# Transformer stack with gated, linear and hybrid attention mixers and feed-forward blocks

A Trainium2 kernel in Tile, and a series of changes to it. Each change is traced through the code, then its result is given.

The kernel runs 512 tokens of width 1024 through feed-forward blocks and three kinds of mixer, with most operands split into a high and a low `F32R` part so that `mm3` keeps precision with three matmuls. Projections load weights through `load` and `piece`, accumulate into `ps` banks and hand them to an evacuation function. Work that should come later is pushed by `after` onto a heap keyed by an estimated clock `clk`; each `mm` and `tr` adds its cost to `clk`, and `tick`, `ensure` and `flush` pop the entry with the smallest due time. In `hybrid_mixer`, `attend` pipelines scores, probabilities and values, and after every turn `fill` traces 1.2 µs of the generator `rest`, which holds the compression branch and the convolution branch. Tile derives every semaphore from the order in which the instructions are traced, and gives slots per tag.

## The kernel

This version passes the check below. Parts that the changes do not touch are left out, as marked.

~~~python
from contextlib import ExitStack
import heapq
import math
from itertools import chain
import concourse.bass as bass
import concourse.tile as tile
from concourse import mybir
F32 = mybir.dt.float32
F32R = mybir.dt.float32r
I32 = mybir.dt.int32
AF = mybir.ActivationFunctionType
ALU = mybir.AluOpType
AX = mybir.AxisListType
S = 512
D = 1024
NT = 4
KB = 8
FF = 2816
FB = 22
EPS = 1e-6
def rows(ap, n):
    return bass.AP(tensor=ap.tensor, offset=ap.offset, ap=[[0, 128], [1, n]])
HALF = [slice(0, 512), slice(512, 1024)]
def tok(t):
    return slice(t * 128, t * 128 + 128)
class Core:
    def __init__(self, ctx, tc):
        self.tc, self.nc = tc, tc.nc
        pool = lambda name, **k: ctx.enter_context(tc.tile_pool(name=name, **k))
# ... lines 30 to 38 left out
        self.mhalf = self.const.tile([128, 1], F32, name="mhalf")
        self.nc.vector.memset(self.mhalf, -0.5)
        self.x = [self.res.tile([128, D], F32, name=f"x{t}") for t in range(NT)]
        self.clk, self.seq, self.queue, self.inside = 0.0, 0, [], False
    def after(self, us, fn, tag=None):
        self.seq += 1
        heapq.heappush(self.queue, (self.clk + us, self.seq, tag, fn))
    def pop(self):
        fn = heapq.heappop(self.queue)[3]
        was, self.inside = self.inside, True
        fn()
        self.inside = was
    def tick(self):
        while not self.inside and self.queue and self.queue[0][0] <= self.clk:
            self.pop()
    def ensure(self, tag):
        while any(e[2] == tag for e in self.queue):
            self.pop()
    def flush(self):
        while self.queue:
            self.pop()
    def mm(self, out, a, b, start, stop, us=None, loose=False):
        r = self.nc.tensor.matmul(out, a, b, start=start, stop=stop, skip_group_check=loose)
        n = 1
        for d in b.shape[1:]:
            n *= d
        self.clk += us if us is not None else max(n, 128) * 0.42e-3
        self.tick()
        return r
    def tr(self, out, src):
        self.clk += 0.213
        self.nc.tensor.transpose(out, src, self.ident)
        self.tick()
    def mm3(self, out, a, b, start, stop):
        self.mm(out, a[0], b[0], start, False)
        self.mm(out, a[0], b[1], False, False)
        return self.mm(out, a[1], b[0], False, stop)
    def bank(self, shape=(128, 512)):
        return self.psum.tile(list(shape), F32, name="ps")
    def big(self, shape, dtype=F32, name="big"):
        return self.arena.tile(list(shape), dtype, name=name, tag="big", bufs=4)
    def mid(self, shape, dtype=F32, name="mid"):
        return self.arena.tile(list(shape), dtype, name=name, tag="mid", bufs=7)
    def small(self, n, name="sm"):
        return self.arena.tile([128, n], F32, name=name, tag="sm", bufs=1)
    def load(self, ap, shape):
        raw = self.wraw.tile(list(shape), F32, name="raw")
        self.nc.sync.dma_start(raw, ap)
        return raw
    def split_to(self, hi, lo, src):
        self.nc.scalar.copy(hi, src)
        self.nc.vector.tensor_sub(lo, src, hi.bitcast(F32))
    def piece(self, src):
        hi = self.wsp.tile(list(src.shape), F32R, name="wh")
        lo = self.wsp.tile(list(src.shape), F32R, name="wl")
        self.split_to(hi, lo, src)
        return hi, lo
    def rstd(self, ss, n, w, k=1.0):
        nc = self.nc
        r = self.tiny.tile([128, w], F32, name="rstd")
        nc.vector.tensor_scalar(r, ss, 1.0 / (n * k * k), EPS / (k * k), op0=ALU.mult, op1=ALU.add)
        nc.gpsimd.tensor_tensor(r, r, self.mhalf.to_broadcast([128, w]), op=ALU.pow)
        return r
    def new_xt(self):
        self.xh = self.big([128, KB, S], F32R, "xth")
        self.xl = self.big([128, KB, S], F32R, "xtl")
    def put_x(self, t, b, ps):
        dst = (slice(None), slice(4 * b, 4 * b + 4), tok(t))
        self.split_to(self.xh[dst], self.xl[dst], ps)
    def inv(self, ss, eps):
        nc = self.nc
        m = self.tiny.tile([128, 1], F32, name="rstd")
        nc.vector.tensor_scalar(m, ss[:, 0:1], ss[:, 1:2], eps, op0=ALU.add, op1=ALU.add)
        nc.gpsimd.tensor_tensor(m, m, self.mhalf, op=ALU.pow)
        return m
    def norm_in(self, t, g, wait, put, acc=None):
        nc = self.nc
        x = self.x[t]
        acc = acc or [self.bank() for _ in range(2)]
        xp = self.tmp.tile([128, D], F32, name="xn")
        ss = self.tiny.tile([128, 2], F32, name="ss2")
# ... lines 120 to 124 left out
        dg = self.diag.tile([128, 128], F32, name="dg")
        self.normed = nc.vector.tensor_scalar(dg, self.ident, r, None, op0=ALU.mult).ins
        def pe():
            for b in range(2):
                ps = self.bank((128, 4, 128))
                for j in range(4):
                    self.mm(ps[:, j], xp[:, tok(4 * b + j)], dg, True, True, us=0.213)
                put(t, b, ps)
        self.after(wait, pe, ("xt", t))
    def new_forms(self):
        self.sums = []
        self.raw4 = self.big([128, 4, 4, 256], F32, "raw4")
        self.forms = {}
        for n in ("11", "12", "22", "s1", "s2", "s3", "s4"):
            f = self.mid([128, 2, 4, 256], F32R, "f" + n)
            self.forms[n] = f[:, 0], f[:, 1]
# ... lines 141 to 144 left out
        def form(n, src):
            self.split_to(self.forms[n][0][:, :, c], self.forms[n][1][:, :, c], src)
# ... lines 147 to 165 left out
    def need_x(self, *ts):
        for t in ts:
            self.ensure(("xt", t))
    def outproj(self, wd, n, part, late, finish, order=None):
        acc = [[self.bank() for _ in range(2)] for _ in range(NT)]
        hs, ws, raw = [], [], None
        def step(t, k):
            for b in range(2):
                self.mm3(acc[t][b], (hs[k][0][:, tok(t)], hs[k][1][:, tok(t)]), ws[k][b], k == 0, k == n - 1)
# ... lines 175 to 184 left out
        for t in range(NT):
            for k in range(n - late, n):
                step(t, k)
            finish(t, acc[t])
    def proj_tok(self, w, c0, n, evac, tok_outer=False):
        ws = []
        for q in range(2):
            raw = self.load(w[q * 512:q * 512 + 512, c0:c0 + n].rearrange("(k p) c -> p k c", p=128), (128, 4, n))
            ws += [self.piece(raw[:, r]) for r in range(4)]
        def step(ps, t, k):
            self.mm3(ps[:, :n], (self.xh[:, k, tok(t)], self.xl[:, k, tok(t)]), ws[k], k == 0, k == KB - 1)
        if tok_outer:
            for t in range(NT):
                self.need_x(t)
                ps = self.bank()
                for k in range(KB):
                    step(ps, t, k)
                    yield
                evac(t, ps)
        else:
            self.need_x(*range(NT))
            ps = [self.bank() for _ in range(NT)]
            for k in range(KB):
                for t in range(NT):
                    step(ps[t], t, k)
                    yield
            for t in range(NT):
                evac(t, ps[t])
    def proj_feat(self, w, c0, n, evac):
        self.need_x(*range(NT))
        raw = self.load(w[:, c0:c0 + n].rearrange("(k p) c -> p k c", p=128), (128, KB, n))
        w2 = [self.piece(raw[:, 4 * q:4 * q + 4]) for q in range(2)]
        ps = self.bank()
        for k in range(KB):
            self.mm3(ps[:n], [w[:, k % 4] for w in w2[k // 4]], (self.xh[:, k], self.xl[:, k]), k == 0, k == KB - 1)
            yield
        evac(ps)
    def ffn(self, wg, wu, wd, finish, conv=None, late=4):
# ... lines 223 to 228 left out
        X = self.forms
        def hp(p):
            return h3[p // 4][:, 2 * (p % 4):2 * (p % 4) + 2]
        def weights(w, p):
# ... lines 233 to 239 left out
            nc.gpsimd.tensor_sub(b21, b11, b21)
            def rest():
                for i, src in ((6, b11), (7, b12), (3, b22)):
                    r[i] = self.piece(src)
            return r, b21, rest
        def prod(bank, c0, form, w, start):
            f = X[form]
            out = bank[:, c0:c0 + 256]
            for k in range(4):
                a, b = (w[0][:, k], w[1][:, k]), (f[0][:, k], f[1][:, k])
                self.mm(out, a[0], b[0], start and k == 0, False, loose=True)
                self.mm(out, a[0], b[1], False, False, loose=True)
                self.mm(out, a[1], b[0], False, k == 3, loose=True)
        todo = [(w, n, p) for p in range(FB // 2) for n, w in ((0, wg), (1, wu))]
        live, ahead = {}, 2
        def quad(d, j, e):
            return d[:, j].rearrange("p (a e c) -> p a e c", a=2, e=2)[:, :, e]
        def half(bank, e):
            return bank[:, 256 * e:256 * e + 256].rearrange("p (a c) -> p a c", a=2)
# ... lines 259 to 268 left out
        def second(m):
            s = live[m]
            s.w[4] = self.piece(s.b21)
            prod(s.c, 256, "22", s.w[4], True)
# ... lines 273 to 285 left out
        def last(m):
# ... lines 287 to 295 left out
            else:
                c = self.tmp.tile([128, 2, S], F32, name="xn")
# ... lines 298 to 322 left out
        def part(f):
            q = jit[f // 2 % 2][:, f % 2]
            self.split_to(q[:, 0], q[:, 1], h3[f // 8][:, f % 8])
            return q[:, 0], q[:, 1]
        self.outproj(wd, FB, part, late, finish)
    def stack_q(self, q2, t, pt):
        nc = self.nc
        for e in range(2):
            src = pt[e * 64:e * 64 + 64]
            nc.scalar.copy(q2[0:64, e::2, tok(t)], src)
            nc.vector.tensor_sub(q2[64:128, e::2, tok(t)], src, q2[0:64, e::2, tok(t)].bitcast(F32))
    def attend(self, units, mask8, srings, prings, depth=3, fill=None, share=0.0):
        nc = self.nc
        ns, np_ = len(srings), len(prings)
        def scores(m, u):
            n = max(256, (u.i + 1) * 128)
            ps = self.bank()
            self.mm(ps[:, :n], u.q, u.kh[:, :n], True, False)
            self.mm(ps[:, :n], u.q, u.kl[:, :n], False, True)
            s = srings[m % ns]
            nm = self.tiny.tile([128, 1], F32, name="nm")
            den = self.tiny.tile([128, 1], F32, name="den")
            m0 = 384 - 128 * u.i
            nc.vector.tensor_tensor_reduce(out=s[:, :n], in0=ps[:, :n], in1=mask8[:, m0:m0 + n], scale=-0.125,
                                           scalar=3e38, op0=ALU.add, op1=ALU.min, accum_out=nm)
            nc.scalar.activation(s[:, :n], s[:, :n], AF.Exp, bias=nm, scale=-1.0, accum_out=den)
            rec = self.tiny.tile([128, 1], F32, name="rec")
            nc.vector.reciprocal(rec, den)
            dg = self.diag.tile([128, 128], F32, name="dg")
            if u.gate is None:
                nc.gpsimd.tensor_scalar(dg, self.ident, rec, None, op0=ALU.mult)
            else:
                nc.gpsimd.tensor_scalar(dg, self.ident, rec, u.gate, op0=ALU.mult, op1=ALU.mult)
            return lambda: probs(m, u, s, dg)
        def probs(m, u, s, dg):
            pt = self.bank()
            for j in range(u.i + 1):
                self.mm(pt[:, tok(j)], s[:, tok(j)], dg, True, True, us=0.213)
            hi, lo = prings[m % np_]
            n = (u.i + 1) * 128
            self.split_to(hi[:, :n], lo[:, :n], pt[:, :n])
            return lambda: values(u, hi, lo)
        def values(u, hi, lo):
            po = u.out()
            dst = po.tile[:64, tok(u.i)]
            with ExitStack() as st:
                if po.last is not None:
                    st.enter_context(self.tc.issue_after(po.last.ins))
                for j in range(u.i + 1):
                    vh, vl = u.v(j)
                    self.mm(dst, vh, hi[:, tok(j)], u.start and j == 0, False, us=0.056)
                    self.mm(dst, vh, lo[:, tok(j)], False, False, us=0.056)
                    po.last = self.mm(dst, vl, hi[:, tok(j)], False, u.stop and j == u.i, us=0.056)
            if u.done is not None:
                u.done()
        s1, s2 = [], []
        def turn():
            if s1:
                s2.append(s1.pop(0)())
            if len(s2) > 1 or not s1:
                s2.pop(0)()
            if fill is not None:
                fill(share)
        for m, u in enumerate(units):
            if u.before is not None:
                u.before()
            s1.append(scores(m, u))
            if len(s1) >= depth:
                turn()
        while s1 or s2:
            turn()
class Finish:
    def __init__(self, k, post=None, scale=1.0, pre=None, out=None, forms=False):
        self.k, self.post, self.scale, self.pre, self.out, self.forms = k, post, scale, pre, out, forms
        self.fresh, self.mix = True, None
    def start(self):
        self.buf = self.k.big([128, 2, D], F32, "gains")
        for e, g in enumerate((self.post, self.pre)):
            if g is not None:
                self.k.nc.sync.dma_start(self.buf[:, e], rows(g, D))
    def __call__(self, t, acc):
# ... lines 404 to 413 left out
        else:
            post = self.buf[:, 0]
            sq = k.tmp.tile([128, D], F32, name="xn")
            ss = k.tiny.tile([128, 2], F32, name="ss2")
# ... lines 418 to 434 left out
    def __init__(self, tile):
        self.tile, self.last = tile, None
class Unit:
    def __init__(self, **k):
        self.gate = self.done = self.before = None
        self.start = self.stop = True
        self.__dict__.update(k)
def go(gen):
    for _ in gen:
        pass
def even_mixer(k, p, late, finish):
# ... lines 446 to 463 left out
    def ev_v(t, ps):
        g = k.tmp.tile([128, 512], F32, name="xn")
        nc.scalar.activation(g, ps, AF.Gelu)
        st = k.tiny.tile([128, 6], F32, name="st")
        mv = k.tiny.tile([128, 2], F32, name="mv")
# ... lines 469 to 487 left out
        def pe():
            pt = k.bank()
            for t in range(NT):
                k.tr(pt[:, tok(t)], ug[:, t, tok(f)])
            nc.scalar.copy(aT[:, f], pt)
# ... lines 493 to 497 left out
    def qk_norm(ps, g, dst):
        p3 = ps.rearrange("p (h c) -> p h c", h=8)
        sq = k.tmp.tile([128, 512], F32, name="xn")
        nc.scalar.activation(sq, ps, AF.Square)
        ss = k.tiny.tile([128, 8], F32, name="ss8")
# ... lines 503 to 506 left out
    def ev_q(t, ps):
        qn = k.tmp.tile([128, 8, 64], F32, name="xn")
        qk_norm(ps, gq, qn)
        def pe():
            pt = k.bank((128, 4, 128))
            for j in range(4):
                k.tr(pt[:, j], qn[:, 2 * j:2 * j + 2])
            k.stack_q(q2, t, pt)
        k.after(4, pe, "q")
# ... lines 516 to 526 left out
    def keys(h):
        kd = k.tmp.tile([128, NT, 2, 64], F32, name="xn")
        nc.gpsimd.tensor_copy(kd, kn[:, :, h].unsqueeze(2).to_broadcast([128, NT, 2, 64]))
        def pe():
            pk = k.bank()
            for t in range(NT):
                k.tr(pk[:, tok(t)], kd[:, t])
            k.split_to(khr[:, h % 4], klr[:, h % 4], pk)
        return pe
    units, kf = [], {}
    for h in range(8):
        po = Bank(None)
        def out(po=po):
            if po.tile is None:
                po.tile = k.bank()
            return po
        def done(po=po, h=h):
            b = (h % 2) * 64
            nc.scalar.copy(oT[b:b + 64, h // 2], po.tile[:64])
# ... lines 546 to 558 left out
    def part(f):
        hh, hl = hs[:, f % 4], hs[:, 4 + f % 4]
        k.split_to(hh, hl, aT[:, f] if f < 4 else oT[:, f - 4])
        return hh, hl
    k.outproj(p["w_out"], 8, part, late, finish)
def gla_mixer(k, p, late, finish):
    nc, tc = k.nc, k.tc
    SC = 128 ** -0.5
    v = k.big([128, NT, D], F32, "v")
    wa = k.tmp.tile([16, 512], F32, name="xn")
# ... lines 569 to 573 left out
    def ev_v(t, ps, c):
        nc.scalar.copy(v[:, t, c:c + 512], ps)
# ... lines 576 to 578 left out
    ga = k.tmp.tile([16, S], F32, name="xn")
    def ev_ga(ps):
        nc.scalar.copy(ga, ps[:16])
        k.after(2, log_a, "ga")
# ... lines 583 to 605 left out
    def exps(h):
        bh = b[:, h].rearrange("p (t c) -> p t c", t=NT)
        d = k.tmp.tile([128, NT, 128], F32, name="xn")
        d2 = k.tmp.tile([128, NT, 128], F32, name="xn")
# ... lines 610 to 618 left out
    def ev_q(ps, h):
        d, d2, f, bh = e[h]
        p3 = ps.rearrange("p (t c) -> p t c", t=NT)
        q3 = qt[:, h].rearrange("p (t c) -> p t c", t=NT)
        nc.vector.scalar_tensor_tensor(q3, p3, SC, d, op0=ALU.mult, op1=ALU.mult)
        nc.vector.scalar_tensor_tensor(bh, p3, SC, bh, op0=ALU.mult, op1=ALU.mult)
        k.split_to(qsh[:, h], qsl[:, h], b[:, h])
    def ev_k(ps, h):
        d, d2, f, bh = e[h]
        p3 = ps.rearrange("p (t c) -> p t c", t=NT)
        nc.vector.tensor_mul(kt[:, h].rearrange("p (t c) -> p t c", t=NT), p3, d2)
        nc.vector.tensor_mul(ks[:, h].rearrange("p (t c) -> p t c", t=NT), p3, f)
# ... lines 631 to 636 left out
    for c in range(2):
        go(k.proj_tok(p["w_in"], 2048 + 512 * c, 512, lambda t, ps: nc.scalar.activation(r[c][:, t], ps, AF.Silu)))
    k.flush()
    H = k.big([128, KB * S], F32R, "H")
    L = k.big([128, KB * S], F32R, "L")
# ... lines 642 to 644 left out
    nc.sync.dma_start(low, p["low"])
    cut = lambda c, n: (H[:, c:c + n], L[:, c:c + n])
    def scores(t):
        ps = k.bank((128, 4, 128))
        for h in range(4):
            k.mm(ps[:, h], kt[:, h, tok(t)], qt[:, h, tok(t)], True, True, us=0.22)
        am = k.tmp.tile([128, 4, 128], F32, name="xn")
        nc.gpsimd.memset(am, 0.0)
        nc.vector.copy_predicated(am, low.bitcast(I32).unsqueeze(1).to_broadcast([128, 4, 128]), ps)
        k.split_to(*[a.rearrange("p (h c) -> p h c", h=4) for a in cut(3072 + 512 * (t % 2), 512)], am)
    def keys(t):
        ps = k.bank()
        for h in range(4):
            k.tr(ps[:, tok(h)], ks[:, h, tok(t)])
        k.split_to(*cut(1024 + 512 * (t % 2), 512), ps)
    def vals(t):
        k.split_to(*cut(0, 1024), v[:, t])
    def update(t):
        for g in range(2):
            ps = k.bank((128, 2, 256))
            for h in (2 * g, 2 * g + 1):
                c = 1024 + 512 * (t % 2) + 128 * h
                k.mm3(ps[:, h - 2 * g], cut(c, 128), cut(256 * h, 256), True, True)
                if t == 0:
                    nc.vector.tensor_copy(st[:, h], ps[:, h - 2 * g])
                else:
                    nc.vector.scalar_tensor_tensor(st[:, h], st[:, h], dec[:, h, t:t + 1], ps[:, h - 2 * g],
                                                   op0=ALU.mult, op1=ALU.add)
    def outs(t):
        for g in range(2):
            ps = k.bank((128, 2, 256))
            for h in (2 * g, 2 * g + 1):
# ... lines 677 to 679 left out
                if t:
                    k.mm3(o, (qsh[:, h, tok(t)], qsl[:, h, tok(t)]), cut(2048 + 256 * h, 256), False, True)
            y = k.tmp.tile([128, 2, 256], F32, name="xn")
            ss = k.tiny.tile([128, 2], F32, name="ss2")
# ... lines 684 to 692 left out
    def turn(t):
        if not out:
            oh = k.big([128, KB, S], F32R, "oh")
            out["h"] = [oh[:, 0:4], oh[:, 4:8]]
            out["l"] = k.big([128, KB, S], F32R, "ol")
        for g in range(2):
            ps = k.bank((128, 4, 128))
# ... lines 700 to 705 left out
    for t in range(NT):
# ... lines 707 to 715 left out
        if t == NT - 1:
            for j in range(NT):
                turn(j)
    k.outproj(p["w_out"], 8, lambda f: (out["h"][f // 4][:, f % 4], out["l"][:, f]), late, finish)
NCMP = 31
def rope_tables(k, pos, inv_freq):
    nc = k.nc
    c16 = k.const.tile([128, NT, 16], F32, name="c16")
    s16 = k.const.tile([128, NT, 16], F32, name="s16")
    pi = k.tmp.tile([128, NT], I32, name="xn")
# ... lines 726 to 731 left out
    nc.vector.tensor_mul(ang, pf.unsqueeze(2).to_broadcast([128, NT, 8]), fr.unsqueeze(1).to_broadcast([128, NT, 8]))
    big = 1.5 * 2.0 ** 23
    nc.vector.tensor_scalar(q, ang, 1.0 / (2 * math.pi), None, op0=ALU.mult)
    nc.vector.tensor_scalar(q, q, big, None, op0=ALU.add)
    nc.vector.tensor_scalar(q, q, -big, None, op0=ALU.add)
    rest, part = 2 * math.pi, ang
    for bits in (5, 13, 21, None):
        c = rest if bits is None else math.floor(rest * 2.0 ** bits) / 2.0 ** bits
        rest -= c
        nc.vector.scalar_tensor_tensor(r, q, -c, part, op0=ALU.mult, op1=ALU.add)
        part = r
    lim = 3.1415925
    nc.vector.tensor_scalar(r, r, -lim, lim, op0=ALU.max, op1=ALU.min)
    nc.scalar.activation(s16[:, :, 8:16], r, AF.Sin)
    nc.vector.tensor_scalar(s16[:, :, 0:8], s16[:, :, 8:16], -1.0, None, op0=ALU.mult)
# ... lines 747 to 749 left out
    nc.vector.tensor_copy(c16[:, :, 8:16], c16[:, :, 0:8])
    return c16, s16
def hybrid_mixer(k, p, cs, late, finish):
    nc, tc = k.nc, k.tc
    w_in = p["w_in"]
    c16, s16 = cs
    cst = k.mid([128, 2048], F32, "cst")
    at = [0]
    def cell(*sh):
        n = math.prod(sh)
        c = cst[:, at[0]:at[0] + n]
        at[0] += n
        if len(sh) > 1:
            names = "abcd"[:len(sh)]
            c = c.rearrange(f"p ({' '.join(names)}) -> p {' '.join(names)}", **dict(zip(names, sh)))
        return c
    small = {}
    for n, sh in (("pe", (2, 16)), ("cw", (3, 4)), ("gn", (8,)), ("cm", (NT, NCMP)), ("rv", (1,)), ("causal", (640,))):
        small[n] = cell(*sh)
        nc.sync.dma_start(small[n], p[n])
    causal = small["causal"]
    w2k, w2v = cell(2, 2, 64), cell(2, 64)
    for e in range(2):
        nc.sync.dma_start(w2k[:, :, e], p["w2_k"].rearrange("(c p) d -> p c d", p=128))
    nc.sync.dma_start(w2v, p["w2_v"].rearrange("(c p) d -> p c d", p=128))
    gs, kc, vc, hk0 = cell(NT, 24), cell(2, 62), cell(2, 64), cell(2, 62)
    rab = cell(2, 8, 16)
    ra, rb = rab[:, 0], rab[:, 1]
    hu, hk1 = [rab.rearrange("p a b c -> p (a b c)")[:, n:n + 124].rearrange("p (c n) -> p c n", c=2)
               for n in (0, 124)]
    k2 = k.mid([128, 4, S], F32, "k2")
    kkt = k.big([128, 2, 4, S], F32R, "kk")
    vvt = k.mid([128, 2, NT, 2, 128], F32R, "vv")
    kk, vv = (kkt[:, 0], kkt[:, 1]), (vvt[:, 0], vvt[:, 1])
    misc = k.mid([128, 2048], F32, "misc")
    pc = misc[:, 0:1024].rearrange("p (g s) -> p g s", g=2)
    ring = [misc[:, 1024 + 256 * e:1280 + 256 * e] for e in range(4)]
    kds = [z.rearrange("p (g e c) -> p g e c", g=2, e=2) for z in ring]
    scs = [z.rearrange("p (h n) -> p h n", h=8) for z in ring]
    count = [0]
    def rope(x, t, nh):
        a, b = ra[:, :nh], rb[:, :nh]
        g = nc.gpsimd
        bc = lambda z, c0, c1: z[:, t, c0:c1].unsqueeze(1).to_broadcast([128, nh, c1 - c0])
        g.tensor_mul(a, x[:, :, 0:16], bc(c16, 0, 16))
        g.tensor_mul(b[:, :, 0:8], x[:, :, 8:16], bc(s16, 0, 8))
        g.tensor_mul(b[:, :, 8:16], x[:, :, 0:8], bc(s16, 8, 16))
        g.tensor_add(x[:, :, 0:16], a, b)
    def keys(t, src, kind):
        kd = kds[count[0] % 4]
        count[0] += 1
        nc.scalar.copy(kd, src.rearrange("p (g c) -> p g c", g=2).unsqueeze(2).to_broadcast([128, 2, 2, 64]))
        rope(kd.rearrange("p g e c -> p (g e) c"), t, 4)
        def pe():
            ps = k.bank((128, 4, 128))
            for g in range(2):
                k.tr(ps[:, g], kd[:, g])
            k.split_to(kk[0][:, 2 * kind:2 * kind + 2, tok(t)], kk[1][:, 2 * kind:2 * kind + 2, tok(t)],
                       ps[:, :2])
        k.after(3, pe, ("kk", t))
    def ev_b(t, ps):
        cd = k.tmp.tile([128, 4, 2, 64], F32, name="xn")
        nc.scalar.copy(cd, ps[:, 0:256].rearrange("p (g c) -> p g c", g=4).unsqueeze(2).to_broadcast([128, 4, 2, 64]))
        def pe():
            pk = k.bank((128, 4, 128))
            for c in range(4):
                k.tr(pk[:, c], cd[:, c])
            c0 = t * 128
            nc.scalar.copy(k2[0:64, :, c0:c0 + 128], pk[0:64])
            e = 1 if t == 0 else 0
            nc.vector.tensor_copy(k2[64:128, :, c0 + e - 1:c0 + 127], pk[64:128, :, e:])
        k.after(1.5, pe, "k2")
        keys(t, ps[:, 256:384], 0)
        k.split_to(vv[0][:, t, 0], vv[1][:, t, 0], ps[:, 384:512])
    go(k.proj_tok(w_in, 512, 512, ev_b, tok_outer=True))
    flat = {}
    def flats(kind):
        f = k.tmp.tile([128, 16, 2, NCMP], F32, name="xn")
        for g in range(2):
            for u in range(2):
                src = k2[:, 2 * kind + g, 16 * u:496 + 16 * u].rearrange("p (n l e) -> p l n e", n=NCMP, l=8)
                nc.vector.tensor_add(f[:, 8 * u:8 * u + 8, g], src[:, :, :, 0],
                                     small["pe"][:, kind, 8 * u:8 * u + 8].unsqueeze(2).to_broadcast([128, 8, NCMP]))
        dst = k.mid([128, 16, 2, 2 * NCMP], F32R, "flat")
        k.split_to(dst[:, :, 0], dst[:, :, 1], f.rearrange("p l g n -> p l (g n)"))
        flat[kind] = dst
    def flats2():
        k.ensure("k2")
        flats(0)
        flats(1)
    k.after(4, flats2, "fl")
    def ev_c(t, ps):
        keys(t, ps[:, 0:128], 1)
        k.split_to(vv[0][:, t, 1], vv[1][:, t, 1], ps[:, 128:256])
        nc.scalar.activation(gs[:, t], ps[:, 256:280], AF.Exp, scale=-1.0)
        nc.vector.tensor_scalar(gs[:, t], gs[:, t], 1.0, None, op0=ALU.add)
        nc.vector.reciprocal(gs[:, t], gs[:, t])
    go(k.proj_tok(w_in, 1024, 280, ev_c, tok_outer=True))
    def ev_a(t, ps):
        rq = k.tmp.tile([128, 8, 64], F32, name="xn")
        nc.scalar.copy(rq, ps.rearrange("p (h c) -> p h c", h=8))
        def raw():
            pt = k.bank((128, 4, 128))
            for j in range(4):
                k.tr(pt[:, j], rq[:, 2 * j:2 * j + 2])
            nc.scalar.copy(qr[:, :, tok(t)], pt)
            rope(rq, t, 8)
            k.after(3, turned, ("q", t))
        def turned():
            pt = k.bank((128, 4, 128))
            for j in range(4):
                k.tr(pt[:, j], rq[:, 2 * j:2 * j + 2])
            k.stack_q(q2, t, pt)
        k.after(1, raw, ("q", t))
    nc.gpsimd.memset(kc, 0.0)
    def hidden(kind, w1):
        ps = k.bank()
        for q in range(2):
            raw = k.load(w1[q * 1024:q * 1024 + 1024].rearrange("(l p) c -> p l c", p=128), (128, 8, 256))
            for r in range(4):
                w = k.piece(raw[:, 2 * r:2 * r + 2])
                for l in range(2):
                    m = 8 * q + 2 * r + l
                    f = flat[kind][:, m].rearrange("p e c -> p (e c)")
                    k.mm(ps[:124, :256], f, w[0][:, l], m == 0, False)
                    k.mm(ps[:124, :256], f, w[1][:, l], False, m == 15)
                    yield
        h = k.tmp.tile([124, 256], F32, name="xn")
        nc.scalar.copy(h, ps[:124, :256])
        k.after(4, lambda: turned_h(kind, h), "pc")
    def turned_h(kind, h):
        hk = (hk0, hk1)[kind]
        ps = k.bank((128, 2, 2, 62))
        for c in range(2):
            k.clk += 0.21
            nc.tensor.transpose(ps[:, c].rearrange("p e n -> p (e n)"), h[:, tok(c)], k.ident[:124, :124])
        nc.scalar.copy(hk, ps[:, :, 0])
        nc.vector.tensor_add(hk, ps[:, :, 1], hk)
        v = nc.vector
        v.tensor_mul(hu, hk, hk)
        v.tensor_scalar(hu, hu, 0.044715, 1.0, op0=ALU.mult, op1=ALU.add)
        v.tensor_mul(hu, hu, hk)
        nc.scalar.activation(hu, hu, AF.Exp, scale=-2 * (2 / math.pi) ** 0.5)
        v.tensor_scalar(hu, hu, 1.0, None, op0=ALU.add)
        v.reciprocal(hu, hu)
        if kind == 0:
            v.tensor_mul(hk, hk, hu)
        else:
            hv = k.tmp.tile([128, 2, 2, 4, 32], F32, name="xn")
            nc.gpsimd.memset(hv, 0.0)
            for a in range(4):
                v.tensor_mul(hv[:, :, :, a, 0:NCMP], hk.rearrange("p c (g n) -> p c g n", g=2),
                             hu.rearrange("p c (g n) -> p c g n", g=2))
        k.after(10, comp_k if kind == 0 else lambda: comp_v(hv), "pc")
    def comp_k():
        ps = k.bank((128, 2, NCMP))
        for c in range(2):
            k.mm(ps, w2k[:, c], hk0[:, c], c == 0, c == 1, us=0.21)
        nc.vector.tensor_copy(kc[0:64, :, 0:NCMP], ps[0:64])
        nc.scalar.copy(kc[64:128, :, NCMP:62], ps[64:128])
        for t in range(NT):
            k.after(2.5 + 2 * t, lambda t=t: comp_scores(t), "pc")
    def comp_v(hv):
        for g in range(2):
            ps = k.bank()
            for c in range(2):
                k.mm(ps[:, :64], hv[:, c, g], w2v[:, c], c == 0, c == 1, us=0.43)
            nc.vector.tensor_copy(vc[:, g], ps[:, :64])
    def comp_scores(t):
        k.ensure(("q", t))
        ps = k.bank((128, 4, 128))
        for j in range(4):
            k.mm(ps[:, j, 0:62], qr[:, j, tok(t)], kc[:, j // 2], True, True, us=0.21)
        sc = scs[t]
        nc.gpsimd.memset(sc[:, :, NCMP:32], 0.0)
        s4 = sc.rearrange("p (j e) n -> p j e n", j=4)[:, :, :, 0:NCMP]
        nc.vector.tensor_add(s4, ps[:, :, 0:62].rearrange("p j (e n) -> p j e n", e=2),
                             small["cm"][:, t].unsqueeze(1).unsqueeze(1).to_broadcast([128, 4, 2, NCMP]))
        s3 = sc[:, :, 0:NCMP]
        mx = k.tiny.tile([128, 8], F32, name="mx")
        nc.vector.reduce_max(mx, s3, axis=AX.X)
        nc.vector.tensor_sub(s3, s3, mx.unsqueeze(2).to_broadcast([128, 8, NCMP]))
        nc.scalar.activation(s3, s3, AF.Exp, scale=0.125)
        den = k.tiny.tile([128, 8], F32, name="den8")
        nc.vector.reduce_sum(den, s3, axis=AX.X)
        nc.vector.reciprocal(den, den)
        nc.vector.tensor_mul(den, den, gs[:, t].rearrange("p (h b) -> p h b", b=3)[:, :, 0])
        if t == 0:
            nc.vector.tensor_scalar(den, den, small["rv"], None, op0=ALU.mult)
        nc.vector.tensor_mul(s3, s3, den.unsqueeze(2).to_broadcast([128, 8, NCMP]))
        def turn():
            ps = k.bank((128, 2, 128))
            for g in range(2):
                k.tr(ps[:, g], sc[:, 4 * g:4 * g + 4])
            nc.scalar.copy(pc[:, :, tok(t)], ps)
        k.after(6, turn, "pc")
    q2 = k.big([128, 8, S], F32R, "q2")
    qr = k.mid([128, 4, S], F32, "qr")
    go(k.proj_tok(w_in, 0, 512, ev_a, tok_outer=True))
    k.ensure("fl")
    def others():
        yield from hidden(0, p["w1_k"])
        yield from hidden(1, p["w1_v"])
        yield from conv_steps(k, p, small["cw"], small["gn"], w_in)
    rest = others()
    def fill(us):
        end = k.clk + us
        while k.clk < end:
            if next(rest, 0) is None:
                continue
            break
    p["sq"] = misc[:, 1536:2048]
    oT = k.mid([128, 4, S], F32, "oT")
    oq = misc[:, 1024:1536]
    pr = k.mid([128, 4, S], F32R, "pr")
    sr = k.mid([128, 4, S], F32, "sr")
    units, early = [], []
    for h in range(8):
        g, b = h // 4, (h % 2) * 64
        po = Bank(None)
        def out(po=po):
            if po.tile is None:
                po.tile = k.bank()
            return po
        def comp(ps, start, h=h, g=g):
            a = 32 * (h % 4)
            k.mm(ps[:64], vc[a:a + 32, g], pc[a:a + 32, g], start, True, us=0.86)
        def done(po=po, h=h, b=b, comp=comp):
            dst = oT[b:b + 64, h // 2]
            if h < 2:
                nc.scalar.copy(dst, po.tile[:64])
                early.append((dst, comp))
                return
            k.ensure("pc")
            while early:
                ps = k.bank()
                o, c = early.pop()
                c(ps, True)
                nc.vector.tensor_add(o, ps[:64], o)
                if not early:
                    squares(k, oq, oT[:, 0], True)
            with tc.issue_after(po.last.ins):
                comp(po.tile, False)
            nc.scalar.copy(dst, po.tile[:64])
            if h % 2:
                squares(k, oq, oT[:, h // 2], False)
        for i in range(NT):
            for kind in range(2):
                u = Unit(q=q2[:, h, tok(i)], kh=kk[0][:, 2 * kind + g], kl=kk[1][:, 2 * kind + g], i=i, out=out,
                         gate=gs[:, i, 3 * h + 1 + kind:3 * h + 2 + kind], start=False, stop=False,
                         v=lambda j, kind=kind, g=g: tuple(z[:, j, kind, g * 64:g * 64 + 64] for z in vv))
                if i == 0 and kind == 0:
                    u.start = True
                if h == 0 and kind == 0:
                    u.before = lambda i=i: [k.ensure(z) for z in (("q", i), ("kk", i), ("kk", max(i, 1)))]
                if i == NT - 1 and kind == 1:
                    u.stop, u.done = h < 2, done
                units.append(u)
    k.attend(units, causal, [sr[:, j] for j in range(4)], [(pr[:, 2 * j], pr[:, 2 * j + 1]) for j in range(2)],
             fill=fill, share=1.2)
    go(rest)
    k.flush()
    hs = k.big([128, 4, 2, S], F32R, "hs")
    ss = k.bank()
    for t in range(NT):
        k.mm(ss[:, t:t + 1], oq[:, tok(t)], k.ones, True, True, us=0.06)
    finish.mix = p["yc"], k.rstd(ss[:, 0:NT], 512, NT)
    def part(f):
        gained(k, hs[:, f], oT[:, f], small["gn"][:, f:f + 1])
        return hs[:, f, 0], hs[:, f, 1]
    k.outproj(p["w_out"], 4, part, late, finish)
def gained(k, dst, src, g):
    k.nc.scalar.activation(dst[:, 0], src, AF.Copy, scale=g)
    k.nc.vector.scalar_tensor_tensor(dst[:, 1], src, g, dst[:, 0].bitcast(F32), op0=ALU.mult, op1=ALU.subtract)
def squares(k, acc, src, first):
    if first:
        k.nc.scalar.activation(acc, src, AF.Square)
    else:
        sq = k.tmp.tile([128, S], F32, name="xn")
        k.nc.scalar.activation(sq, src, AF.Square)
        k.nc.gpsimd.tensor_add(acc, acc, sq)
def conv_steps(k, p, cw, gn, w_in):
    nc = k.nc
    cv = k.mid([128, 4, S], F32, "cv")
    for f in range(4):
        keep = {}
        def ev(ps, n):
            keep[n] = ps
        yield from k.proj_feat(w_in, 1816 + 128 * f, 128, lambda ps: ev(ps, "c"))
        u = k.tmp.tile([128, S], F32, name="xn")
        nc.scalar.copy(u, keep["c"])
        yield from k.proj_feat(w_in, 2328 + 128 * f, 128, lambda ps: ev(ps, "x"))
        nc.vector.tensor_mul(u, keep["x"], u)
        y = cv[:, f]
        nc.scalar.activation(y, u, AF.Copy, scale=cw[:, 2, f:f + 1])
        for j in (1, 2):
            nc.vector.scalar_tensor_tensor(y[:, j:], u[:, :S - j], cw[:, 2 - j, f:f + 1], y[:, j:],
                                           op0=ALU.mult, op1=ALU.add)
        yield from k.proj_feat(w_in, 1304 + 128 * f, 128, lambda ps: ev(ps, "b"))
        nc.vector.tensor_mul(y, keep["b"], y)
        for e in ((), (0, 1), (2,), (3,))[f]:
            squares(k, p["sq"], cv[:, e], e == 0)
    yc = p["yc"] = k.big([128, NT, D], F32, "yc")
    hc = k.big([128, 4, 2, S], F32R, "hc")
    ws, rs = [], []
    for e in range(2):
        raw = k.load(p["w_out"][512 + 256 * e:768 + 256 * e].rearrange("(k p) c -> p k c", p=128), (128, 2, D))
        ws += [[k.piece(raw[:, j, HALF[b]]) for b in range(2)] for j in range(2)]
    for f in range(4):
        gained(k, hc[:, f], cv[:, f], gn[:, 4 + f:5 + f])
    def norm():
        ss = k.bank()
        for t in range(NT):
            k.mm(ss[:, t:t + 1], p["sq"][:, tok(t)], k.ones, True, True, us=0.06)
        rs.append(k.rstd(ss[:, 0:NT], 512, NT))
    k.after(3, norm, "cn")
    for t in range(NT):
        for b in range(2):
            ps = k.bank()
            for f in range(4):
                k.mm3(ps, (hc[:, f, 0, tok(t)], hc[:, f, 1, tok(t)]), ws[f][b], f == 0, f == 3)
                yield
            k.ensure("cn")
            nc.scalar.activation(yc[:, t, HALF[b]], ps, AF.Copy, scale=rs[0][:, t:t + 1])
LATE = 4
DEPTH = 2
FFN_N = ("w_gate", "w_up", "w_down")
def program(tc, a, out):
    with ExitStack() as ctx:
# ... lines 1079 to 1082 left out
        k.ident = k.const.tile([128, 128], F32, name="ident")
        nc.sync.dma_start(k.ident, a["ident"])
        k.ones = k.const.tile([128, 1], F32, name="ones")
# ... lines 1086 to 1091 left out
        for l in range(DEPTH):
            fin = Finish(k, pre=a["norm_ffn_g"][l], forms=True)
            if l % 2 == 0:
                p = {n: a["ev_" + n] for n in ("w_in", "ln_g", "ln_b", "wsT", "bsT", "q_g", "k_g", "w_out")}
                p.update(mask8=a["mask8"], low=a["low"])
                even_mixer(k, p, LATE, fin)
            else:
                p = {n: a["od_" + n] for n in ("w_in", "w_a2", "ba", "head_g", "w_out")}
                p.update(low=a["low"])
                gla_mixer(k, p, LATE, fin)
            pre = a["norm_mix_g"][l + 1] if l + 1 < DEPTH else a["ffn1_norm_pre_2"][0]
            k.ffn(*[a["ffn_" + n][l] for n in FFN_N], Finish(k, pre=pre, forms=l + 1 == DEPTH), conv=a["ffn_conv"][l], late=LATE)
        cs = rope_tables(k, a["positions_2"], a["inv_freq"])
        for l in range(DEPTH):
            k.ffn(*[a[f"ffn1_{n}_2"][l] for n in FFN_N],
                  Finish(k, post=a["ffn1_norm_post_2"][l], scale=0.5, pre=a["mix_norm_pre_2"][l]), late=LATE)
            p = {n: a[m][l] for n, m in (("w_in", "w_in_2"), ("w1_k", "cmp_w1_k_2"), ("w2_k", "cmp_w2_k_2"),
                                         ("w1_v", "cmp_w1_v_2"), ("w2_v", "cmp_w2_v_2"), ("w_out", "w_out_2"),
                                         ("pe", "pe_2"), ("cw", "cw_2"), ("gn", "gn_2"))}
            p.update(cm=a["cm"], rv=a["rv"], causal=a["causal"])
            hybrid_mixer(k, p, cs, LATE,
                         Finish(k, post=a["mix_norm_post_2"][l], pre=a["ffn2_norm_pre_2"][l], forms=True))
            last = l + 1 == DEPTH
            k.ffn(*[a[f"ffn2_{n}_2"][l] for n in FFN_N],
                  Finish(k, post=a["ffn2_norm_post_2"][l], scale=0.5, out=out if last else None,
                         pre=None if last else a["ffn1_norm_pre_2"][l + 1], forms=True), late=LATE)
        k.flush()
def arrays(i):
    import numpy as np
    i = {n: np.asarray(v) for n, v in i.items()}
    a = {n: i[n] for n in ("norm_mix_g", "norm_ffn_g", "ffn_w_gate", "ffn_w_up", "ffn_w_down", "positions_2",
# ... lines 1123 to 1126 left out
    a["x"] = i["x"][0]
    for n, m in (("w_in", "w_in"), ("ln_g", "a_ln_g"), ("ln_b", "a_ln_b"), ("q_g", "q_g"), ("k_g", "k_g"),
                 ("w_out", "w_out")):
        a["ev_" + n] = i["ev_" + m][0]
    a["ev_wsT"] = i["ev_a_ws"][0].transpose(2, 0, 1)
    a["ev_bsT"] = i["ev_a_bs"][0].T
    for n in ("w_in", "w_a2", "head_g", "w_out"):
        a["od_" + n] = i["od_" + n][0]
    a["od_ba"] = i["od_b_a"][0].reshape(4, 128).T
# ... lines 1136 to 1154 left out
def kernel(**inputs):
# ... lines 1156 to 1159 left out
    for n, v in arrays(inputs).items():
        feed[f"in_{n}_dram"] = v
        a[n] = nc.dram_tensor(f"in_{n}_dram", v.shape, mybir.dt.from_np(v.dtype), kind="ExternalInput").ap()
    out = nc.dram_tensor("out_0_dram", (1, S, D), F32, kind="ExternalOutput").ap()
# ... lines 1164 to 1168 left out
~~~

## The check

Each version is built for the chip and then run in the instruction-level simulator with its race detector on. The run must end, and the outputs must be finite and agree with the reference within bounds. A version can fail by a data race (a PSUM bank conflict among them), a semaphore race, a deadlock, NaN or inf, wrong values, a read of memory that it has not written, or a refusal by the build. The simulator fills memory that was never written with NaN and refuses most reads of bytes that still belong to an earlier tile. Tile gives a tile its slot at its first write; tiles of one tag take their slots in the order in which the code first writes them, while other ready work may be reordered; a deadlock over slots is found when the kernel is built.

## Change 1, to the kernel above

~~~diff
--- before.py
+++ after.py
@@ -772,11 +772,10 @@
     for e in range(2):
         nc.sync.dma_start(w2k[:, :, e], p["w2_k"].rearrange("(c p) d -> p c d", p=128))
     nc.sync.dma_start(w2v, p["w2_v"].rearrange("(c p) d -> p c d", p=128))
-    gs, kc, vc, hk0 = cell(NT, 24), cell(2, 62), cell(2, 64), cell(2, 62)
+    gs, kc, vc, hk = cell(NT, 24), cell(2, 62), cell(2, 64), cell(2, 62)
     rab = cell(2, 8, 16)
     ra, rb = rab[:, 0], rab[:, 1]
-    hu, hk1 = [rab.rearrange("p a b c -> p (a b c)")[:, n:n + 124].rearrange("p (c n) -> p c n", c=2)
-               for n in (0, 124)]
+    hu = rab.rearrange("p a b c -> p (a b c)")[:, 0:124].rearrange("p (c n) -> p c n", c=2)
     k2 = k.mid([128, 4, S], F32, "k2")
     kkt = k.big([128, 2, 4, S], F32R, "kk")
     vvt = k.mid([128, 2, NT, 2, 128], F32R, "vv")
@@ -876,9 +875,8 @@
                     yield
         h = k.tmp.tile([124, 256], F32, name="xn")
         nc.scalar.copy(h, ps[:124, :256])
-        k.after(4, lambda: turned_h(kind, h), "pc")
+        k.after(2, lambda: turned_h(kind, h), "pc")
     def turned_h(kind, h):
-        hk = (hk0, hk1)[kind]
         ps = k.bank((128, 2, 2, 62))
         for c in range(2):
             k.clk += 0.21
@@ -900,11 +898,11 @@
             for a in range(4):
                 v.tensor_mul(hv[:, :, :, a, 0:NCMP], hk.rearrange("p c (g n) -> p c g n", g=2),
                              hu.rearrange("p c (g n) -> p c g n", g=2))
-        k.after(10, comp_k if kind == 0 else lambda: comp_v(hv), "pc")
+        k.after(7, comp_k if kind == 0 else lambda: comp_v(hv), "pc")
     def comp_k():
         ps = k.bank((128, 2, NCMP))
         for c in range(2):
-            k.mm(ps, w2k[:, c], hk0[:, c], c == 0, c == 1, us=0.21)
+            k.mm(ps, w2k[:, c], hk[:, c], c == 0, c == 1, us=0.21)
         nc.vector.tensor_copy(kc[0:64, :, 0:NCMP], ps[0:64])
         nc.scalar.copy(kc[64:128, :, NCMP:62], ps[64:128])
         for t in range(NT):
@@ -948,9 +946,12 @@
     go(k.proj_tok(w_in, 0, 512, ev_a, tok_outer=True))
     k.ensure("fl")
     def others():
+        conv = conv_steps(k, p, small["cw"], small["gn"], w_in)
+        for _ in range(16):
+            yield next(conv)
         yield from hidden(0, p["w1_k"])
         yield from hidden(1, p["w1_v"])
-        yield from conv_steps(k, p, small["cw"], small["gn"], w_in)
+        yield from conv
     rest = others()
     def fill(us):
         end = k.clk + us
~~~

The change replaces `hk0` and `hk1` with one cell `hk`, shortens two queue delays to 2 and 7, and runs sixteen `conv_steps` steps before `hidden`. Two things are to be checked: whether `comp_k` is traced with `hk` still holding the kind 0 result, and whether the open bank and the tile `u` that `conv` holds across `hidden` leave slots for the tiles written meanwhile.

`turned_h(0)` is due 2 after `hidden(0)` ends; with its 0.42 of transposes, `comp_k` is due 9.56 after that end. `hidden(1)` needs three fills and ends at 6.84, so `turned_h(1)` is due at 8.84. The heap pops the smaller, so kind 1 overwrites `hk` before `comp_k` reads it. That fault shows only as values in a run; a deadlock over slots is met earlier, at the build.

Tag `mid` has `bufs=7`, held by `cst`, `vv`, `misc`, two `flat`, `qr` and `sr`, which took the slot of `k2`. `pr` is first written in `probs(0)`, in the first turn, and needs a `flat` to end. The readers of `flat` are the matmuls of `hidden`.

The second turn traces `values(0)`, which first writes the `po` bank and reads `pr`. The sixteen `conv` steps last into the ninth fill, so the `ps` tile of `hidden(0)` comes behind `po` in its tag, however many banks are free. `pr` waits for `flat`, `flat` for `hidden(0)`, its bank for `po`, and `po` for `pr`.

Verdict: it deadlocks.

Result: the version deadlocked.

~~~text
DeadlockException: Deadlock detected!
Tile pr_16315 (needed by I-16352, InstTensorCopy from kernel.py::89) is waiting for a slot of tag 'mid' of pool 'arena' (bufs=7); all of that tag's slots are held by cst_15636, flat_15964, flat_15972, misc_15649, qr_16102, sr_16316, vv_15648.
Tile raw_16907 (needed by I-16908, InstDMACopy from kernel.py::86) is waiting for a slot of tag 'raw' (without tag= or offset=, a tile's tag is its name) of pool 'wraw' (bufs=2); all of that tag's slots are held by raw_16772, raw_16841.
Tile wh_16782 (needed by I-16784, InstTensorCopy from kernel.py::89) is waiting for a slot of tag 'wh' (without tag= or offset=, a tile's tag is its name) of pool 'wsp' (bufs=11); all of that tag's slots are held by wh_16496, wh_16500, wh_16643, wh_16651, wh_16678, wh_16686, wh_16696, wh_16723, wh_16731, wh_16739, wh_16774.
[cut]
~~~

## Change 2, to the kernel above

~~~diff
--- before.py
+++ after.py
@@ -900,7 +900,8 @@
             for a in range(4):
                 v.tensor_mul(hv[:, :, :, a, 0:NCMP], hk.rearrange("p c (g n) -> p c g n", g=2),
                              hu.rearrange("p c (g n) -> p c g n", g=2))
-        k.after(10, comp_k if kind == 0 else lambda: comp_v(hv), "pc")
+        k.after(7, comp_k if kind == 0 else lambda: comp_v(hv), "pc")
+    comp_done = []
     def comp_k():
         ps = k.bank((128, 2, NCMP))
         for c in range(2):
~~~

The change shortens the delay before `comp_k` and `comp_v` from 10 to 7 and adds an empty list, `comp_done`. Two things are to be checked: whether `comp_k` and `comp_v` are still traced after the writes of `hk0` and `hv` that they read, and whether the `ps` and `xn` tiles, in the resulting order of first writes, can all get their slots.

`turned_h` pushes `comp_k` or `comp_v` in its last statement, after `v.tensor_mul(hk, hk, hu)` for kind 0 and after the four multiplies into `hv` for kind 1. `after` only pushes, so the function is traced later at 7 just as at 10. `hk0` is a cell of its own: kind 1 writes `hk1`, `hu` and a new `hv`, so a `turned_h` for kind 1 in between leaves `hk0` alone.

The `ps` tile of `hidden(0)` is first written in the first fill, before `values(0)` in the second turn writes `po`. `hidden(0)` can therefore end, release a `flat` and give `pr` its slot.

The bank of `comp_k` is filled from `w2k` and `hk0` and emptied by two copies; those of `comp_v` are filled from `hv` and `w2v` and emptied by `tensor_copy`. Neither reads a tile that is first written later. `hv` ends with `comp_v`, and the shorter delay puts no more `xn` tiles between its first write and that read. No wait closes on itself.

Verdict: it passes the check.

Result: the version passed the check.

## Change 3, to the kernel above

~~~diff
--- before.py
+++ after.py
@@ -916,7 +916,6 @@
                 k.mm(ps[:, :64], hv[:, c, g], w2v[:, c], c == 0, c == 1, us=0.43)
             nc.vector.tensor_copy(vc[:, g], ps[:, :64])
     def comp_scores(t):
-        k.ensure(("q", t))
         ps = k.bank((128, 4, 128))
         for j in range(4):
             k.mm(ps[:, j, 0:62], qr[:, j, tok(t)], kc[:, j // 2], True, True, us=0.21)
~~~

The change removes `k.ensure(("q", t))` from the start of `comp_scores`. Two things are to be checked: whether `raw` has written `qr[:, :, tok(t)]` on every path by which the queue reaches `comp_scores(t)`, and whether the ring slot behind `scs[t]` is no longer needed as a `kds` buffer when `comp_scores(t)` writes it.

`raw` for `t` is pushed by `ev_a(t)`, due 1 later. `go(k.proj_tok(w_in, 0, 512, ev_a, tok_outer=True))` runs all four `ev_a` to the end before `attend` first calls `fill`, so at some clock C the last `raw` is queued with due time C + 1.

`comp_scores(t)` is pushed by `comp_k`, which `turned_h(0)` pushes, which the end of `hidden(0)` pushes. The delays 4, 10 and 2.5 make it due after C + 16.5. `tick`, `ensure` and `flush` all use `heapq.heappop`, smallest due time first, so every `raw` is traced first on each path, and Tile orders its copy into `qr` before the matmul.

`scs[t]` and `kds[t]` share `ring[t]`. The last users of `kds` are the `("kk", t)` functions that `ev_c` queues 3 ahead. The query projection then adds 32 × 0.645 = 20.6 to `clk`, ticking at every matmul, so all of them are popped before `attend` begins. `comp_scores` then writes all 32 columns per head before its `turn` reads them.

Verdict: it passes the check.

Result: the version passed the check.

## Change 4, on top of change 2

~~~diff
--- before.py
+++ after.py
@@ -772,11 +772,10 @@
     for e in range(2):
         nc.sync.dma_start(w2k[:, :, e], p["w2_k"].rearrange("(c p) d -> p c d", p=128))
     nc.sync.dma_start(w2v, p["w2_v"].rearrange("(c p) d -> p c d", p=128))
-    gs, kc, vc, hk0 = cell(NT, 24), cell(2, 62), cell(2, 64), cell(2, 62)
+    gs, kc, vc, hk = cell(NT, 24), cell(2, 62), cell(2, 64), cell(2, 62)
     rab = cell(2, 8, 16)
     ra, rb = rab[:, 0], rab[:, 1]
-    hu, hk1 = [rab.rearrange("p a b c -> p (a b c)")[:, n:n + 124].rearrange("p (c n) -> p c n", c=2)
-               for n in (0, 124)]
+    hu = rab.rearrange("p a b c -> p (a b c)")[:, 0:124].rearrange("p (c n) -> p c n", c=2)
     k2 = k.mid([128, 4, S], F32, "k2")
     kkt = k.big([128, 2, 4, S], F32R, "kk")
     vvt = k.mid([128, 2, NT, 2, 128], F32R, "vv")
@@ -876,9 +875,8 @@
                     yield
         h = k.tmp.tile([124, 256], F32, name="xn")
         nc.scalar.copy(h, ps[:124, :256])
-        k.after(4, lambda: turned_h(kind, h), "pc")
+        k.after(2, lambda: turned_h(kind, h), "pc")
     def turned_h(kind, h):
-        hk = (hk0, hk1)[kind]
         ps = k.bank((128, 2, 2, 62))
         for c in range(2):
             k.clk += 0.21
@@ -901,11 +899,10 @@
                 v.tensor_mul(hv[:, :, :, a, 0:NCMP], hk.rearrange("p c (g n) -> p c g n", g=2),
                              hu.rearrange("p c (g n) -> p c g n", g=2))
         k.after(7, comp_k if kind == 0 else lambda: comp_v(hv), "pc")
-    comp_done = []
     def comp_k():
         ps = k.bank((128, 2, NCMP))
         for c in range(2):
-            k.mm(ps, w2k[:, c], hk0[:, c], c == 0, c == 1, us=0.21)
+            k.mm(ps, w2k[:, c], hk[:, c], c == 0, c == 1, us=0.21)
         nc.vector.tensor_copy(kc[0:64, :, 0:NCMP], ps[0:64])
         nc.scalar.copy(kc[64:128, :, NCMP:62], ps[64:128])
         for t in range(NT):
@@ -917,7 +914,6 @@
                 k.mm(ps[:, :64], hv[:, c, g], w2v[:, c], c == 0, c == 1, us=0.43)
             nc.vector.tensor_copy(vc[:, g], ps[:, :64])
     def comp_scores(t):
-        k.ensure(("q", t))
         ps = k.bank((128, 4, 128))
         for j in range(4):
             k.mm(ps[:, j, 0:62], qr[:, j, tok(t)], kc[:, j // 2], True, True, us=0.21)
@@ -946,13 +942,14 @@
         k.after(6, turn, "pc")
     q2 = k.big([128, 8, S], F32R, "q2")
     qr = k.mid([128, 4, S], F32, "qr")
-    go(k.proj_tok(w_in, 0, 512, ev_a, tok_outer=True))
-    k.ensure("fl")
-    def others():
-        yield from hidden(0, p["w1_k"])
-        yield from hidden(1, p["w1_v"])
-        yield from conv_steps(k, p, small["cw"], small["gn"], w_in)
-    rest = others()
+    comp = iter(())
+    for n, _ in enumerate(k.proj_tok(w_in, 0, 512, ev_a, tok_outer=True)):
+        if n == 8:
+            k.ensure("fl")
+            comp = chain(hidden(0, p["w1_k"]), hidden(1, p["w1_v"]))
+        next(comp, 0), next(comp, 0)
+    go(comp)
+    rest = conv_steps(k, p, small["cw"], small["gn"], w_in)
     def fill(us):
         end = k.clk + us
         while k.clk < end:
@@ -964,7 +961,7 @@
     oq = misc[:, 1024:1536]
     pr = k.mid([128, 4, S], F32R, "pr")
     sr = k.mid([128, 4, S], F32, "sr")
-    units, early = [], []
+    units, dones = [], []
     for h in range(8):
         g, b = h // 4, (h % 2) * 64
         po = Bank(None)
@@ -972,28 +969,19 @@
             if po.tile is None:
                 po.tile = k.bank()
             return po
-        def comp(ps, start, h=h, g=g):
+        def done(po=po, h=h, g=g, b=b):
             a = 32 * (h % 4)
-            k.mm(ps[:64], vc[a:a + 32, g], pc[a:a + 32, g], start, True, us=0.86)
-        def done(po=po, h=h, b=b, comp=comp):
-            dst = oT[b:b + 64, h // 2]
-            if h < 2:
-                nc.scalar.copy(dst, po.tile[:64])
-                early.append((dst, comp))
-                return
-            k.ensure("pc")
-            while early:
-                ps = k.bank()
-                o, c = early.pop()
-                c(ps, True)
-                nc.vector.tensor_add(o, ps[:64], o)
-                if not early:
-                    squares(k, oq, oT[:, 0], True)
             with tc.issue_after(po.last.ins):
-                comp(po.tile, False)
-            nc.scalar.copy(dst, po.tile[:64])
+                k.mm(po.tile[:64], vc[a:a + 32, g], pc[a:a + 32, g], False, True, us=0.86)
+            nc.scalar.copy(oT[b:b + 64, h // 2], po.tile[:64])
             if h % 2:
-                squares(k, oq, oT[:, h // 2], False)
+                squares(k, oq, oT[:, h // 2], h == 1)
+        def both(last=done, h=h):
+            dones.append(last)
+            if h % 2:
+                k.ensure("pc")
+                while dones:
+                    dones.pop(0)()
         for i in range(NT):
             for kind in range(2):
                 u = Unit(q=q2[:, h, tok(i)], kh=kk[0][:, 2 * kind + g], kl=kk[1][:, 2 * kind + g], i=i, out=out,
@@ -1004,7 +992,7 @@
                 if h == 0 and kind == 0:
                     u.before = lambda i=i: [k.ensure(z) for z in (("q", i), ("kk", i), ("kk", max(i, 1)))]
                 if i == NT - 1 and kind == 1:
-                    u.stop, u.done = h < 2, done
+                    u.done = both
                 units.append(u)
     k.attend(units, causal, [sr[:, j] for j in range(4)], [(pr[:, 2 * j], pr[:, 2 * j + 1]) for j in range(2)],
              fill=fill, share=1.2)
~~~

The change interleaves `hidden` with the query projection, merges `hk0` and `hk1` into `hk`, drops an `ensure` from `comp_scores`, and finishes heads in pairs through `both`. Two things are to be checked: whether `comp_k` reads `hk` before `turned_h` for kind 1 writes it, and whether `raw` has written `qr[:, :, tok(t)]` before `comp_scores(t)` reads it.

Each `n` costs 0.645 for the projection, and 0.43 for two `hidden` steps while they last. `hidden(0)` uses `n` 8 to 15 and ends at `n == 16`, clock A. `turned_h(0)` is popped at A + 2.03 and adds 0.42, so `comp_k` is due at A + 9.45 and is popped inside `n == 23`. `hidden(1)` ends at `n == 24`, A + 11.15, which makes `turned_h(1)` due at A + 13.15. `comp_k` reads `hk` first.

`comp_k` finishes at A + 10.07 and pushes `comp_scores(t)` at `2.5 + 2 * t`, so `comp_scores(3)` is due at A + 18.57. Steps 24 to 31 belong to token block 3, and `ev_a(3)` is called only after `n == 31`.

With the functions popped meanwhile, `clk` passes A + 18.57 inside `n == 29`. `comp_scores(3)` is traced there and its matmul reads `qr[:, j, tok(3)]`, while the `raw` for block 3 is not even queued. Those columns of `qr` have never been written, and the bytes are still those of an earlier tile in the slot.

Verdict: it reads memory that it has not written, or goes out of bounds.

Result: the version read memory that it had not written, or went out of bounds.

~~~text
RuntimeError: Attempt to read data for sbuf tensor qr_16102 (id: 2071) accessed memory that's potentially conflicting with
  - jit_14735 (line 81, 
~~~

## Change 5, on top of change 3

~~~diff
--- before.py
+++ after.py
@@ -1,7 +1,6 @@
 from contextlib import ExitStack
 import heapq
 import math
-from itertools import chain
 import concourse.bass as bass
 import concourse.tile as tile
 from concourse import mybir
@@ -772,11 +771,10 @@
     for e in range(2):
         nc.sync.dma_start(w2k[:, :, e], p["w2_k"].rearrange("(c p) d -> p c d", p=128))
     nc.sync.dma_start(w2v, p["w2_v"].rearrange("(c p) d -> p c d", p=128))
-    gs, kc, vc, hk0 = cell(NT, 24), cell(2, 62), cell(2, 64), cell(2, 62)
+    gs, kc, vc, hk = cell(NT, 24), cell(2, 62), cell(2, 64), cell(2, 62)
     rab = cell(2, 8, 16)
     ra, rb = rab[:, 0], rab[:, 1]
-    hu, hk1 = [rab.rearrange("p a b c -> p (a b c)")[:, n:n + 124].rearrange("p (c n) -> p c n", c=2)
-               for n in (0, 124)]
+    hu = rab.rearrange("p a b c -> p (a b c)")[:, 0:124].rearrange("p (c n) -> p c n", c=2)
     k2 = k.mid([128, 4, S], F32, "k2")
     kkt = k.big([128, 2, 4, S], F32R, "kk")
     vvt = k.mid([128, 2, NT, 2, 128], F32R, "vv")
@@ -861,6 +859,10 @@
                 k.tr(pt[:, j], rq[:, 2 * j:2 * j + 2])
             k.stack_q(q2, t, pt)
         k.after(1, raw, ("q", t))
+    q2 = k.big([128, 8, S], F32R, "q2")
+    qr = k.mid([128, 4, S], F32, "qr")
+    go(k.proj_tok(w_in, 0, 512, ev_a, tok_outer=True))
+    k.ensure("fl")
     nc.gpsimd.memset(kc, 0.0)
     def hidden(kind, w1):
         ps = k.bank()
@@ -876,9 +878,8 @@
                     yield
         h = k.tmp.tile([124, 256], F32, name="xn")
         nc.scalar.copy(h, ps[:124, :256])
-        k.after(4, lambda: turned_h(kind, h), "pc")
+        k.after(2, lambda: turned_h(kind, h), "pc")
     def turned_h(kind, h):
-        hk = (hk0, hk1)[kind]
         ps = k.bank((128, 2, 2, 62))
         for c in range(2):
             k.clk += 0.21
@@ -900,11 +901,11 @@
             for a in range(4):
                 v.tensor_mul(hv[:, :, :, a, 0:NCMP], hk.rearrange("p c (g n) -> p c g n", g=2),
                              hu.rearrange("p c (g n) -> p c g n", g=2))
-        k.after(10, comp_k if kind == 0 else lambda: comp_v(hv), "pc")
+        k.after(7, comp_k if kind == 0 else lambda: comp_v(hv), "pc")
     def comp_k():
         ps = k.bank((128, 2, NCMP))
         for c in range(2):
-            k.mm(ps, w2k[:, c], hk0[:, c], c == 0, c == 1, us=0.21)
+            k.mm(ps, w2k[:, c], hk[:, c], c == 0, c == 1, us=0.21)
         nc.vector.tensor_copy(kc[0:64, :, 0:NCMP], ps[0:64])
         nc.scalar.copy(kc[64:128, :, NCMP:62], ps[64:128])
         for t in range(NT):
@@ -942,10 +943,6 @@
                 k.tr(ps[:, g], sc[:, 4 * g:4 * g + 4])
             nc.scalar.copy(pc[:, :, tok(t)], ps)
         k.after(6, turn, "pc")
-    q2 = k.big([128, 8, S], F32R, "q2")
-    qr = k.mid([128, 4, S], F32, "qr")
-    go(k.proj_tok(w_in, 0, 512, ev_a, tok_outer=True))
-    k.ensure("fl")
     def others():
         yield from hidden(0, p["w1_k"])
         yield from hidden(1, p["w1_v"])
@@ -962,7 +959,7 @@
     oq = misc[:, 1024:1536]
     pr = k.mid([128, 4, S], F32R, "pr")
     sr = k.mid([128, 4, S], F32, "sr")
-    units, early = [], []
+    units, dones = [], []
     for h in range(8):
         g, b = h // 4, (h % 2) * 64
         po = Bank(None)
@@ -970,28 +967,19 @@
             if po.tile is None:
                 po.tile = k.bank()
             return po
-        def comp(ps, start, h=h, g=g):
+        def done(po=po, h=h, g=g, b=b):
             a = 32 * (h % 4)
-            k.mm(ps[:64], vc[a:a + 32, g], pc[a:a + 32, g], start, True, us=0.86)
-        def done(po=po, h=h, b=b, comp=comp):
-            dst = oT[b:b + 64, h // 2]
-            if h < 2:
-                nc.scalar.copy(dst, po.tile[:64])
-                early.append((dst, comp))
-                return
-            k.ensure("pc")
-            while early:
-                ps = k.bank()
-                o, c = early.pop()
-                c(ps, True)
-                nc.vector.tensor_add(o, ps[:64], o)
-                if not early:
-                    squares(k, oq, oT[:, 0], True)
             with tc.issue_after(po.last.ins):
-                comp(po.tile, False)
-            nc.scalar.copy(dst, po.tile[:64])
+                k.mm(po.tile[:64], vc[a:a + 32, g], pc[a:a + 32, g], False, True, us=0.86)
+            nc.scalar.copy(oT[b:b + 64, h // 2], po.tile[:64])
             if h % 2:
-                squares(k, oq, oT[:, h // 2], False)
+                squares(k, oq, oT[:, h // 2], h == 1)
+        def both(last=done, h=h):
+            dones.append(last)
+            if h % 2:
+                k.ensure("pc")
+                while dones:
+                    dones.pop(0)()
         for i in range(NT):
             for kind in range(2):
                 u = Unit(q=q2[:, h, tok(i)], kh=kk[0][:, 2 * kind + g], kl=kk[1][:, 2 * kind + g], i=i, out=out,
@@ -1000,9 +988,9 @@
                 if i == 0 and kind == 0:
                     u.start = True
                 if h == 0 and kind == 0:
-                    u.before = lambda i=i: [k.ensure(z) for z in (("q", i), ("kk", i), ("kk", max(i, 1)))]
+                    u.before = lambda i=i: (k.ensure(("q", i)), k.ensure(("kk", i)))
                 if i == NT - 1 and kind == 1:
-                    u.stop, u.done = h < 2, done
+                    u.done = both
                 units.append(u)
     k.attend(units, causal, [sr[:, j] for j in range(4)], [(pr[:, 2 * j], pr[:, 2 * j + 1]) for j in range(2)],
              fill=fill, share=1.2)
~~~

The change moves the query projection earlier in the text, merges `hk0` and `hk1` into `hk`, shortens two delays, finishes heads in pairs, and narrows `u.before`. Two things are to be checked: whether all 256 key columns of `kk` that the `i == 0` units read are written before those reads, and whether `comp_k` reads `hk` before `turned_h` for kind 1 writes it.

An `i == 0` unit reads `u.kh[:, :256]`, the columns `tok(0)` and `tok(1)`. The functions that write them are queued by `keys` with delay 3, kind 0 from `ev_b` and kind 1 from `ev_c`. After the last `ev_c` the query projection adds 32 × 0.645 = 20.6 to `clk` and ticks at every matmul. All `("kk", t)` entries are popped by its end, before `attend` traces a unit, so the narrower `u.before` has nothing left to pop.

Let T be the end of `hidden(0)`, in the fourth fill. `turned_h(0)` is popped at T + 2.04, adds 0.42 and makes `comp_k` due at T + 9.46. `hidden(1)` gets 4, 6 and 6 steps in three fills with the units between, ends at T + 8.41 in the seventh, and makes `turned_h(1)` due at T + 10.41. The heap gives `comp_k` first, so it reads the kind 0 result.

`both` calls `k.ensure("pc")` at `h == 1`, ten turns later, so `pc` is complete before either head of the pair reads it. Of `cv` and `oT`, the first to be written takes the `mid` slot of the second `flat` and the other that of `qr`; the readers of each are traced by then.

Verdict: it passes the check.

Result: the version passed the check.

## Change 6, to the kernel above

~~~diff
--- before.py
+++ after.py
@@ -772,11 +772,10 @@
     for e in range(2):
         nc.sync.dma_start(w2k[:, :, e], p["w2_k"].rearrange("(c p) d -> p c d", p=128))
     nc.sync.dma_start(w2v, p["w2_v"].rearrange("(c p) d -> p c d", p=128))
-    gs, kc, vc, hk0 = cell(NT, 24), cell(2, 62), cell(2, 64), cell(2, 62)
+    gs, kc, vc, hk = cell(NT, 24), cell(2, 62), cell(2, 64), cell(2, 62)
     rab = cell(2, 8, 16)
     ra, rb = rab[:, 0], rab[:, 1]
-    hu, hk1 = [rab.rearrange("p a b c -> p (a b c)")[:, n:n + 124].rearrange("p (c n) -> p c n", c=2)
-               for n in (0, 124)]
+    hu = rab.rearrange("p a b c -> p (a b c)")[:, 0:124].rearrange("p (c n) -> p c n", c=2)
     k2 = k.mid([128, 4, S], F32, "k2")
     kkt = k.big([128, 2, 4, S], F32R, "kk")
     vvt = k.mid([128, 2, NT, 2, 128], F32R, "vv")
@@ -876,9 +875,8 @@
                     yield
         h = k.tmp.tile([124, 256], F32, name="xn")
         nc.scalar.copy(h, ps[:124, :256])
-        k.after(4, lambda: turned_h(kind, h), "pc")
+        k.after(2, lambda: turned_h(kind, h), "pc")
     def turned_h(kind, h):
-        hk = (hk0, hk1)[kind]
         ps = k.bank((128, 2, 2, 62))
         for c in range(2):
             k.clk += 0.21
@@ -904,7 +902,7 @@
     def comp_k():
         ps = k.bank((128, 2, NCMP))
         for c in range(2):
-            k.mm(ps, w2k[:, c], hk0[:, c], c == 0, c == 1, us=0.21)
+            k.mm(ps, w2k[:, c], hk[:, c], c == 0, c == 1, us=0.21)
         nc.vector.tensor_copy(kc[0:64, :, 0:NCMP], ps[0:64])
         nc.scalar.copy(kc[64:128, :, NCMP:62], ps[64:128])
         for t in range(NT):
~~~

The change replaces `hk0` and `hk1` with one cell `hk` and shortens the delay before `turned_h` from 4 to 2, keeping the delay of 10 before `comp_k`. Two things are to be checked: whether `hu`, which lies in `rab`, is consumed before `rope` next writes `ra` and `rb`, and whether `comp_k` reads `hk` before `turned_h` for kind 1 writes it.

`rope` is called from `keys` and from `raw`. The last `keys` runs in `ev_c(3)`, before the query projection; the last `raw` is due 1 after that projection ends and is popped in the first fill. `hu` is first written in `turned_h(0)`, after all 16 steps of `hidden(0)`, and is read only inside `turned_h`. No `rope` comes between in this mixer, so `rab` is safe.

Let T be the end of `hidden(0)`, in the fourth fill. `turned_h(0)` is popped at T + 2.04 and adds 0.42; with the delay of 10, `comp_k` is due at T + 12.46. `hidden(1)` gets 4, 6 and 6 steps in three fills with the units between, ends at T + 8.41, and makes `turned_h(1)` due at T + 10.41.

The heap pops `turned_h(1)` first. Its `nc.scalar.copy(hk, ps[:, :, 0])` and the add replace the kind 0 result by the value branch's unactivated sums. `comp_k` multiplies `w2k` by those, so `kc`, the compressed scores and `pc` are finite but wrong.

Verdict: it gives wrong values.

Result: the version gave wrong values.

~~~text
output 0 (1, 512, 1024): relative error 3.025e-01 (under 2e-2 is asked for); farthest at (0, 128, 669): 1.239443063735962 for -4.29279088973999
~~~
